# A change to a kernel

A Trainium2 kernel in raw Bass. Each change is traced through the code before it is run; then its result is given, and at the end why.

## The inputs

From the reference program:

~~~python
D_MODEL = 1024
BATCH = 1
SEQ = 256
DEPTH = 2
M_HEADS = 4
M_HEAD_DIM = 128
M_WIDTH = M_HEADS * M_HEAD_DIM
M_CHUNK = 128
CONV_WIDTH = 4
A_HEADS = 8
A_HEAD_DIM = 64
A_WIDTH = A_HEADS * A_HEAD_DIM
MOBA_BLOCK = 256
MOBA_TOPK = 3
Q_CHUNK = 16
REL_BUCKETS = 32
REL_MAX_DIST = 1024
D_FF_DENSE = 2816
N_EXPERTS = 8
TOP_K = 2
D_FF_EXPERT = 3584
N_DENSE = (DEPTH + 1) // 2
N_MOE = DEPTH // 2
EPS = 1e-6
IN_SIZES = (M_WIDTH, M_WIDTH, M_WIDTH, M_WIDTH, M_HEADS, M_HEADS, A_WIDTH, A_WIDTH, A_WIDTH, D_MODEL, D_MODEL)
IN_WIDTH = sum(IN_SIZES)
kernel_name = 'hybrid_mlstm_moba_moe_block'
_drawn_inputs = setup_inputs
def setup_inputs(seed: int = 0) -> dict:
    key = jax.random.key(seed)
    ks = jax.random.split(key, 24)
    f32 = jnp.float32
    def w(k, shape, fan_in):
        return jax.random.normal(k, shape, f32) * (fan_in ** -0.5)
    def gain(k, shape):
        return 1.0 + 0.05 * jax.random.normal(k, shape, f32)
    return {
        'x': jax.random.normal(ks[0], (BATCH, SEQ, D_MODEL), f32),
        'rel_bias': 0.1 * jax.random.normal(ks[1], (REL_BUCKETS, A_HEADS), f32),
        'mix_norm_g': gain(ks[2], (DEPTH, D_MODEL)),
        'w_in': w(ks[3], (DEPTH, D_MODEL, IN_WIDTH), D_MODEL),
        'conv_w': w(ks[4], (DEPTH, CONV_WIDTH, 2 * M_WIDTH), CONV_WIDTH),
        'conv_b': 0.02 * jax.random.normal(ks[5], (DEPTH, 2 * M_WIDTH), f32),
        'igate_b': 0.1 * jax.random.normal(ks[6], (DEPTH, M_HEADS), f32),
        'fgate_b': 3.0 + 3.0 * jax.random.uniform(ks[7], (DEPTH, M_HEADS), f32),
        'mlstm_norm_g': gain(ks[8], (DEPTH, M_WIDTH)),
        'q_norm_g': gain(ks[9], (DEPTH, A_HEAD_DIM)),
        'k_norm_g': gain(ks[10], (DEPTH, A_HEAD_DIM)),
        'w_branch_a': w(ks[11], (DEPTH, M_WIDTH, D_MODEL), M_WIDTH),
        'w_branch_b': w(ks[12], (DEPTH, A_WIDTH, D_MODEL), A_WIDTH),
        'w_out': w(ks[13], (DEPTH, D_MODEL, D_MODEL), D_MODEL),
        'ffn_norm_g': gain(ks[14], (DEPTH, D_MODEL)),
        'dense_w_gate': w(ks[15], (N_DENSE, D_MODEL, D_FF_DENSE), D_MODEL),
        'dense_w_up': w(ks[16], (N_DENSE, D_MODEL, D_FF_DENSE), D_MODEL),
        'dense_w_down': w(ks[17], (N_DENSE, D_FF_DENSE, D_MODEL), D_FF_DENSE),
        'router_w': w(ks[18], (N_MOE, D_MODEL, N_EXPERTS), D_MODEL),
        'expert_w_gate': w(ks[19], (N_MOE, N_EXPERTS, D_MODEL, D_FF_EXPERT), D_MODEL),
        'expert_w_up': w(ks[20], (N_MOE, N_EXPERTS, D_MODEL, D_FF_EXPERT), D_MODEL),
        'expert_w_down': w(ks[21], (N_MOE, N_EXPERTS, D_FF_EXPERT, D_MODEL), D_FF_EXPERT),
    }
def setup_inputs(seed=0):
    import zlib
    import numpy as np
    out = dict(_drawn_inputs(seed))
    spreads = {}
    factors = {'igate_b': 64.0, 'q_norm_g': 4.535, 'k_norm_g': 3.655}
    for name, (base, spread) in spreads.items():
        noise = np.random.default_rng([zlib.crc32(name.encode()), seed]).standard_normal(out[name].shape)
        drawn = base * np.exp(spread * noise) if base else spread * noise
        out[name] = jnp.asarray(drawn.astype(out[name].dtype))
    for name, factor in factors.items():
        out[name] = (out[name] * factor).astype(out[name].dtype)
    return out
~~~

## The kernel

This version passes the check below. Parts that the changes do not touch are left out, as marked.

~~~python
from contextlib import ExitStack
import concourse.bass as bass
from concourse import mybir
F32 = mybir.dt.float32
F32R = mybir.dt.float32r
I32 = mybir.dt.int32
ALU = mybir.AluOpType
ACT = mybir.ActivationFunctionType
AX = mybir.AxisListType.X
P = 128
D = 1024
KT = D // P
S = 256
A = S // P
NL = 2
MH, MD = 4, 128
AH, AD = 8, 64
# ... lines 18 to 20 left out
NE, FE = 8, 3584
EPS = 1e-6
NEG = -1e30
UNIT, PIECE = 2048, 1024
RAW = 6
RING = 14
PARTS, EXPERT_PARTS = 6, 4
AHEAD, EXPERT_AHEAD = 4, 3
CONV_SPLITS = {1: 11, 3: 12, 5: 13, 6: 14, 7: 15}
COLS = 512
MIX = 60
FFD = FD // COLS * 12 + 6
FFE = FE // COLS * 12
FOUR_PARTS = 12
M0 = [0, MIX + FFD]
DN0 = MIX
EX0 = 2 * MIX + FFD
SHORT = EX0 - FOUR_PARTS
UNITS = FFE // 2
assert SHORT % PARTS == 0 and FOUR_PARTS % EXPERT_PARTS == 0 and FFE % EXPERT_PARTS == 0 and UNITS % RING == 0 and FD % COLS == 256
ROUNDS = 2
# ... lines 42 to 52 stand in the diff
Q0, K0, V0, O0, G0 = 0, MW, 2 * MW, 3 * MW, 4 * MW
AQ0 = G0 + 2 * MH
GA0 = AQ0 + 3 * AW
CHUNK_COLS = [Q0, K0, V0, O0, AQ0, AQ0 + AW, AQ0 + 2 * AW] + [GA0 + COLS * i for i in range(4)]
NCH = len(CHUNK_COLS)
# ... lines 58 to 61 left out
def ffn_order(widths):
    order, at = [], 0
    n = len(widths)
    for c in range(n + 1):
        for kind, cc in (("gate", c), ("up", c), ("down", c - 1)):
# ... lines 67 to 71 left out
def expert_chunks(n):
# ... lines 73 to 77 left out
    order, at = [], 0
    for kind, c in kinds:
        pieces = KT if kind in ("gates", "ups") else 4
        order.append((kind, c, at, pieces))
        at += pieces
    return order
# ... lines 84 to 89 stand in the diff
    out += [(kind, "two", i) for i in range(KT // 2) for kind in ("gate", "up")]
    out += [unit for c in FOUR for unit in down(c)]
    out += [(kind, "single", i) for i in range(KT // 4) for kind in ("gate", "up")]
    return out + [unit for c in TWO + (SINGLE,) for unit in down(c)]
def is_narrow(j):
    return j == 0 or j % 2 == 1
def wide_before(j):
    return j // 2 - 1
def narrow_before(j):
    return (j + 1) // 2
DENSE_W = [COLS] * (FD // COLS) + [FD % COLS]
EXPERT_W = [COLS] * (FE // COLS)
def program(nc, x_in, rel_bias, mix_norm_g, w_in, conv_w, conv_b, igate_b, fgate_b, mlstm_norm_g,
            q_norm_g, k_norm_g, w_branch_a, w_branch_b, w_out, ffn_norm_g, dense_gate, dense_up, dense_down,
            router_w, expert_gate, expert_up, expert_down, consts, bucket_hot, bucket_mask, bias_rows, out):
    with ExitStack() as ctx:
# ... lines 106 to 112 left out
        raw = sb("raw", [P, RAW, UNIT])
# ... lines 114 to 120 left out
        toep = sb("toep", [P, AH, S])
# ... lines 122 to 162 left out
        sg = fb("sg", [P, A, COLS])
        act = fb("act", [P, A, COLS])
        ffn.close()
        halves_of.close()
# ... lines 167 to 179 stand in the diff
        ex_lo = eb("ex_lo", [P, 2, 4, P], F32R)
        once_acts = once_of.enter_context(nc.sbuf_tensor("once_acts", [P, UNIT], F32))
        once_of.close()
        ex_act = eb("ex_act", [P, 2, COLS])
# ... lines 184 to 190 stand in the diff
        over_ga = eb("over_ga", [P, UNIT])
        eb("to_gb", [P, 8])
        xn = eb("xn", [P, A, D])
        spread = eb("spread", [P, 2, A, P], F32R)
# ... lines 195 to 197 left out
        x_narrow = eb("x_narrow", [P, KT, NARROW])
        moe.close()
        keys, gates = [table[:, :, i, :] for i in range(2)]
        gated = rbc[:].rearrange("p (a t) -> p a t", a=A)
# ... lines 202 to 228 left out
        pA = ctx.enter_context(nc.psum_tensor("pA", [P, 4, 512], F32))
# ... lines 230 to 241 left out
            names = "abc"[:len(dims)]
            kw_ = {c: d for c, d in zip(names, dims)}
            return bank[:, 0:n].rearrange(f"p ({' '.join(names)}) -> p {' '.join(names)}", **kw_)
        B0, B1, B2, B3 = [pA[:, i, :] for i in range(4)]
        B4, B5, B6, B7 = [pB[:, i, :] for i in range(4)]
# ... lines 247 to 253 stand in the diff
            loaded_before[RAW_RING[(u - EX0 // 2) % RAW]] += 16
        once_loaded = [sem(f"once_loaded{g}") for g in range(len(ONCE))]
        names = ["w_hi_done", "w_lo_done", "w_used",
# ... lines 257 to 268 left out
                 "n_x_ready", "n_used", "n_silu_done", "n_act_done", "n_turn_psum", "n_turned",
                 "logit_psum", "route_exp", "route_sel", "sel_ready", "rank_psum", "pick_ready", "spread_psum", "spread_ready",
                 "gather_psum", "xg_hi_done", "xg_lo_done",
                 "scatter_psum", "block0_done", "added", "yT_hi", "rstd_ready", "xb_psum", "xb_act", "xb_dve", "router_ready", "choose_chain", "plan_ready", "narrow_psum", "narrow_rows",
# ... lines 273 to 294 stand in the diff
                return low_slots[:]
            if name == "parts":
                return once_parts[:, k, :]
# ... lines 298 to 321 left out
        def wait_loaded(eng, m, j):
            if m == 0:
                eng.wait_ge(s["first_landed"], 16)
            elif m < EX0:
                eng.wait_ge(w_loaded[m // 2 % RAW], 16 * (m // 2 // RAW + 1))
            else:
                wait_unit(eng, (m - EX0) // 2, j)
        def wait_unit(eng, u, j):
            n = u - len(once)
            eng.wait_ge(e_loaded[n % RING],
                        loaded_before[n % RING] + 16 * (n // RING + 1) + 16 * (UNITS // RING) * j)
        def wait_first_unit(eng, u):
# ... lines 334 to 336 left out
            else:
                n = ring_of_first[u]
                eng.wait_ge(e_loaded[n % RING], loaded_before[n % RING] + 16 * (n // RING + 1))
# ... lines 340 to 344 left out
        assert sum(n for kind, c, at, n in expert_order) == FFE and len(EXPERT_W) % 2 == 1
        def ends(order):
            return {(k, c): at + n - 1 for k, c, at, n in order}
        def turns(order):
            at = {}
# ... lines 350 to 355 left out
        def chunk_turns(order):
            at_of = {(kind, c): start for kind, c, start, n in order}
            at = {0: at_of["gates", 0] + 1}
# ... lines 359 to 361 left out
            last = max(c for kind, c in at_of if kind == "down")
# ... lines 363 to 365 left out
        def chunk_ends(order):
            at = {}
# ... lines 368 to 377 left out
        def turn_bank(c):
            return (B6, B7)[c % 2] if c else B4
        def load_pair_count(eng):
            eng.wait_ge(s["plan_ready"], 3)
            return eng.value_load(pair_count[0:1, 0:1], min_val=PAIRS, max_val=PAIRS + MORE_PAIRS)
        def n_bank(c):
            return (B0, B1, B4, B5, B6, B7, B1)[c]
        def n_gate(c):
            return slice(NARROW * (c % 2), NARROW * (c % 2) + NARROW)
        def n_up(c):
            return slice(NARROW - NARROW * (c % 2), P - NARROW * (c % 2))
        def n_turn_bank(p):
            return (B3, B0)[p % 2]
        def spaced(bank):
# ... lines 392 to 400 stand in the diff
            for a in range(A):
                sp.dma_start(x[:, a, :], x_in[0, P * a:P * (a + 1), :]).then_inc(s[f"in_x{a}"], 16)
            rows = [(R_FFNG, ffn_norm_g.rearrange("l (k p) -> (l k) p", p=P)),
# ... lines 404 to 406 left out
            def other_constants():
                sp.dma_start(cst[:, 1:8, :], blocks[:, 1:8, :]).then_inc(s["in_rows"], 16)
                sp.wait_ge(s["vec_zero"], 1)
                for r, src in rows:
                    sp.dma_start(vec_rows[r:r + src.shape[0], :], src).then_inc(s["in_rows"], 16)
            def early_slot(u):
                return raw[:, (u - EX0 // 2) % RAW, :]
            def load(u, src, shape):
                if u >= RAW:
                    sp.wait_ge(s["w_lo_done"], 2 * (u - RAW) + 2)
                dst = early_slot(u).rearrange("p (k n) -> p k n", k=shape)
                sp.dma_start(dst, src).then_inc(w_loaded[u % RAW], 16)
# ... lines 419 to 423 left out
            def first_chunk():
                wv = w_in[0].rearrange("(k p) n -> p k n", p=P)
                for q, landed in enumerate((s["first_landed"], w_loaded[0])):
                    sp.dma_start(raw_slot(q).rearrange("p (k n) -> p k n", k=2),
                                 wv[:, 2 * q:2 * q + 2, Q0:Q0 + COLS]).then_inc(landed, 16)
# ... lines 429 to 433 left out
            def halved(w, u, k0):
                wv = w.rearrange("(k p) (h n) -> p h k n", p=P, h=2)
                sp.wait_ge(s["w_lo_done"], 2 * (u - RAW) + 2)
                sp.dma_start(early_slot(u).rearrange("p (h k n) -> p h k n", h=2, k=2),
                             wv[:, :, k0:k0 + 2, :]).then_inc(w_loaded[u % RAW], 16)
            def dense():
                for kind, c, at, n in dense_order:
# ... lines 441 to 447 left out
                        pass
                    elif kind == "down":
                        n_major(dense_down[0], u, 4 * c, 4)
# ... lines 451 to 466 stand in the diff
                name, k, units = ONCE[g]
                if use:
# ... lines 469 to 478 stand in the diff
                    sp.wait_ge(s["w_used"], EX0)
            def slot_free(j, u):
                n = (ring_of_first[u] if j == 0 else UNITS * j + u - len(once)) - RING
                if n < 0:
                    first_free(*RING_SLOTS[n + RING])
# ... lines 484 to 494 stand in the diff
                def narrow_source(kind, c, i):
                    if kind == "down":
                        return down[:, c:c + 1, UNIT * i:UNIT * (i + 1)], 1
# ... lines 498 to 503 stand in the diff
                def wide_source(kind, c, q):
                    if kind == "down":
                        return down[:, c:c + 1, PIECE * q:PIECE * (q + 2)], 1
                    w = gate if kind in ("gate", "gates") else up
# ... lines 508 to 515 stand in the diff
                            dst = unit_half(u, h, True)
                            part_of = src[:, :, PIECE * h:PIECE * (h + 1)] if k == 1 else src[:, k // 2 * h:k // 2 * (h + 1), :]
                            sp.dma_start(dst.rearrange("p (k n) -> p k n", k=max(k // 2, 1)), part_of)\
                                .then_inc(once_loaded[once[u][0]], 16)
                        continue
                    dst = unit_slot(u, j == 0).rearrange("p (k n) -> p k n", k=k)
                    if j == 0 and u in once:
                        once_free(*once[u])
                        sp.dma_start(dst, src).then_inc(once_loaded[once[u][0]], 16)
                    else:
                        n = ring_of_first[u] if j == 0 else u - len(once)
                        slot_free(j, u)
                        sp.dma_start(dst, src).then_inc(e_loaded[n % RING], 16)
            def chosen_expert(j):
                expert(sp.value_load(experts[0:1, j:j + 1], min_val=0, max_val=NE - 1), j)
            for layer in range(NL):
# ... lines 532 to 538 left out
                if layer:
                    expert(0, 0, range(1))
                for half in range(2):
                    k_major(w_branch_a[layer], u + half, COLS * half, COLS)
# ... lines 543 to 556 stand in the diff
            with sp.If(rounds > PAIRS):
                for j in range(NE, JOBS):
                    chosen_expert(j)
            for a in range(A):
                for half in range(2):
                    sp.wait_ge(s["summed" if half else "last_added"], a + 1)
                    cols = slice(512 * half, 512 * (half + 1))
                    sp.dma_start(out[0, P * a:P * (a + 1), cols], x[:, a, cols]).then_inc(s["stored"], 16)
            sp.wait_ge(s["stored"], 64)
        @block.gpsimd
        def _(g):
# ... lines 568 to 579 left out
            for r, src in ((R_QG, q_norm_g), (R_KG, k_norm_g)):
                for half in range(2):
                    g.dma_start(vec_rows[r:r + NL, AD * half:AD * (half + 1)], src).then_inc(s["in_bias"], 16)
# ... lines 583 to 586 left out
            g.dma_start(toep[:], skew).then_inc(s["toep_loaded"], 16)
# ... lines 588 to 608 left out
        def _(pe):
            mm = nc.tensor.matmul
            def piece(m, work, j=0, between=None, block0=None):
                pe.wait_ge(s["w_lo_done"], piece_count(m, j))
                hi, lo = halves_slot(m)
                for g, (o, (lh, ll), cols, first, swap) in enumerate(work):
                    if between and g == between[0]:
                        between[1]()
                    for n, (l, r) in enumerate(((lh, hi), (lh, lo), (ll, hi))):
                        r = r[:, cols[0]:cols[1]]
                        ins = mm(o, r if swap else l, l if swap else r, start=first and n == 0, stop=True,
                                 skip_group_check=True)
                    if g == block0:
                        ins.then_inc(s["block0_done"], 1)
                ins.then_inc(s["w_used"], 1)
            def left(hi, lo, k, a, n=P):
                return hi[:, k, a * n:(a + 1) * n], lo[:, k, a * n:(a + 1) * n]
            def chunk_piece(m, q, cols, banks, hi, lo, tiles, j=0, between=None, by_block=False):
                kn = PIECE // cols
                order = [(i, a) for i in range(kn) for a in range(tiles)]
                if by_block:
                    order = [(i, a) for a in range(tiles) for i in range(kn)]
# ... lines 631 to 643 left out
            mm(B3[:, R_MIXG:R_FFNG], vec_rows[R_MIXG:R_FFNG, :], ident[R_MIXG:R_FFNG, R_MIXG:R_FFNG],
               is_transpose=True, start=True, stop=True, skip_group_check=True).then_inc(s["vec_psum"], 1)
# ... lines 646 to 660 left out
            def narrow(q, wq):
                pe.wait_ge(s["wg_lo_done"], wq)
                for k in range(KT):
                    pe.wait_ge(s["hT_lo_done"], 4 * q + k // 2 + 1)
                    mm(B5[0:16, 0:S], wg[:, k, :], hT_hi[:, k, :], start=(k == 0), stop=True, skip_group_check=True)
                    ins = mm(B5[0:8, 0:S], wg_hi[:, k, :], hT_lo[:, k, :], start=False, stop=True,
                             skip_group_check=True)
# ... lines 668 to 674 left out
            def halves(p4, half):
                return [p4[:, 2 * (1 - half) + a, :] for a in range(A)]
            def mixer(layer):
# ... lines 678 to 783 left out
                def logits(pair):
# ... lines 785 to 788 left out
                    for i in range(2):
                        lanes = slice(AD * i, AD * (i + 1))
                        mm(pB[:, i, 0:P], qaT[lanes, pair, 0:P], kaT[lanes, pair, 0:P], start=True, stop=True,
                           skip_group_check=True)
                    for i in range(2):
                        lanes = slice(AD * i, AD * (i + 1))
                        mm(pB[:, i, P:P + S], qaT[lanes, pair, P:S], kaT[lanes, pair, :], start=False, stop=True,
                           skip_group_check=True).then_inc(s["lg_psum"], 1)
# ... lines 797 to 804 left out
                def weigh(pair):
# ... lines 806 to 809 left out
                    for n, (a, lo, hi) in enumerate(((0, 0, S), (1, P, S))):
                        for i in range(2):
                            h = 2 * pair + i
                            ins = mm(B7[AD * i:AD * (i + 1), c0 + lo:c0 + hi], av[:, a, AD * h:AD * (h + 1)],
                                     PT[i][:, S * n:S * n + hi - lo], start=(pair % 2 == 0 and n == 0), stop=True,
                                     skip_group_check=True)
# ... lines 816 to 897 left out
            def down_half(m, q, half, by_block=False):
                order = [(i, a) for i in range(2) for a in range(A)]
                if by_block:
                    order = [(i, a) for a in range(A) for i in range(2)]
# ... lines 902 to 955 left out
            mm(B7[:, 8:24], block_of(ONES), sel[:, 0:1, :].broadcast_to([P, 2, NE]), start=False, stop=True,
               skip_group_check=True)
# ... lines 958 to 988 left out
            def turn_gated(bank, rows):
                for a in range(A):
                    ins = turn(bank[:, P * a:P * (a + 1)], rows[:, a, :], a == 0)
                ins.then_inc(s["spread_psum"], 1)
            def scatter_wide(n, a):
                pe.wait_ge(s["y_hi_done"], 2 * n + 2)
                pe.wait_ge(s["y_lo_done"], 2 * n + 2)
                pe.wait_ge(s["spread_ready"], n + 1)
                if a:
                    pe.wait_ge(s["added"], 4 * n + 2)
                for half in range(2):
                    cols = slice(512 * half, 512 * (half + 1))
                    mm((B3, B6)[half], spread[:, 0, a, :], y_hi[:, cols], start=True, stop=True, skip_group_check=True)
                    mm((B3, B6)[half], spread[:, 0, a, :], wide_lo[:, cols], start=False, stop=True,
                       skip_group_check=True).then_inc(s["scatter_psum"], 1)
            def scatter_narrow(n, a, banks, kind=1, start=True):
                pe.wait_ge(s["y_hi_done"], 2 * n + 2)
                for part in range(2):
                    if part:
                        pe.wait_ge(s["y_lo_done"], 2 * n + 2)
                    for half in range(2):
                        rows = slice(NARROW * half, NARROW * (half + 1))
                        ins = mm(banks[half], spread[rows, kind, a, :], (y_lo if part else y_hi)[rows, 0:512],
                                 start=part == 0 and (start or half == 0), stop=True, skip_group_check=True)
                        if part:
                            ins.then_inc(s["scatter_psum"], 1)
            def job(j, w):
                pe.wait_ge(s["n_x_ready"], w + 4)
                for kind, c, at, n in expert_order:
                    if kind == "gate":
                        pe.wait_ge(s["silu_done"], D0 + NCX * w)
                    if kind == "up":
                        pe.wait_ge(s["act_done"], D0 + NCX * w)
                    if kind == "gates" and c:
                        pe.wait_ge(s["silu_done"], D0 + NCX * w + 2 * c + 1)
# ... lines 1024 to 1032 left out
                    for q in range(n):
# ... lines 1034 to 1054 left out
                        if at + q in (14, 22):
                            a = (14, 22).index(at + q)
                            pe.wait_ge(s["spread_ready"], j + 1)
                            if a:
                                pe.wait_ge(s["added"], 4 * j - 2)
                            scatter_narrow(j - 1, a, (B6, B7))
                        if at + q == 71:
                            pe.wait_ge(s["spread_ready"], j + 1)
                            pe.wait_ge(s["added"], 4 * j)
# ... lines 1064 to 1070 stand in the diff
                        wait_first_unit(pe, u)
                    return [unit_half(u, h, not behind) for h in range(2)]
                def gate_or_up(kind, c, k, unit_halves, at):
                    rows = n_gate(c) if kind == "gate" else n_up(c)
                    return mm(n_bank(c)[rows, :], x_narrow[:, k, :],
                              unit_halves[at // 2][:, COLS * (at % 2):COLS * (at % 2 + 1)], start=(k == 0), stop=True,
                              skip_group_check=True)
                def gates_ups(name, i):
                    if name == "single":
                        gate, up = unit("gate", name, i), unit("up", name, i)
                        for n in range(4):
                            gate_or_up("gate", SINGLE, 4 * i + n, gate, n)
                            ins = gate_or_up("up", SINGLE, 4 * i + n, up, n)
                        ins.then_inc(s["n_used"], 2)
                        return
                    chunks_, per = (FOUR, 1) if name == "four" else (TWO, 2)
                    for kind in ("gate", "up"):
                        halves_ = unit(kind, name, i)
                        for n in range(per):
# ... lines 1090 to 1095 stand in the diff
                        ins = turn(n_turn_bank(p)[:, P * q:P * (q + 1)], ex_act[:, p % 2, P * q:P * (q + 1)], q == 0)
                    ins.then_inc(s["n_turn_psum"], 1)
                def down(c):
# ... lines 1099 to 1102 left out
                    acts = act_narrow[:, c // 2 % 2, :, n_up(c)]
                    for n in range(2):
# ... lines 1105 to 1110 left out
                        ins.then_inc(s["n_used"], 1)
                if behind:
                    pe.wait_ge(s["n_x_ready"], i + 2)
                if behind == "wide":
                    pe.wait_ge(s["spread_ready"], j)
                for k in range(KT):
                    if not behind:
                        pe.wait_ge(s["n_x_ready"], k // (KT // 2) + 1)
                    gates_ups("four", k)
# ... lines 1120 to 1122 left out
                    if k in (2, 5) and behind:
# ... lines 1124 to 1126 left out
                        else:
                            pe.wait_ge(s["spread_ready"], j)
                            if a:
                                pe.wait_ge(s["added"], 4 * j - 2)
                            scatter_narrow(j - 1, a, (B3, B6), kind=0)
                if behind:
# ... lines 1133 to 1149 stand in the diff
                    if ahead == "wide":
                        gather_pair(j + 1)
                        turn_gated(B3, gated)
                    else:
                        gather_narrow(j + 1, B6)
                        turn_gated(B7, gated)
                down(4)
                turn_acts(3)
                if not ahead:
                    pe.wait_ge(s["spread_ready"], j + 1)
# ... lines 1160 to 1178 left out
        def _(eng):
# ... lines 1180 to 1187 left out
            def split_to(m_end, w=0, j=0):
                while nxt[0] < min(m_end, cap[0]):
                    m = nxt[0]
                    wait_loaded(eng, m, j)
                    parts = EXPERT_PARTS if m >= SHORT + EXPERT_PARTS else PARTS
                    if m >= PARTS:
                        eng.wait_ge(s["w_used"], piece_count(m - parts, w))
# ... lines 1195 to 1197 left out
            def after(m, w=0, j=0):
                split_to(m + 1 + (EXPERT_AHEAD if m >= EX0 else AHEAD), w, j)
                eng.wait_ge(s["w_used"], piece_count(m, w))
# ... lines 1201 to 1242 left out
            def mixer(layer):
# ... lines 1244 to 1317 left out
                def gate(i, func=ACT.Sigmoid):
# ... lines 1319 to 1339 left out
                for h in range(AH):
# ... lines 1341 to 1352 left out
                    f(PT[h % 2], B6[:, 0:384], ACT.Copy).then_inc(s["PT_ready"], 1)
# ... lines 1354 to 1356 left out
                eng.wait_ge(s["lin_evac"], (NCH - 2) * layer + 7)
# ... lines 1358 to 1380 left out
            f(vec[:, R_MIXG:R_FFNG], B3[:, R_MIXG:R_FFNG], ACT.Copy).then_inc(s["vec_ready"], 1)
# ... lines 1382 to 1430 left out
            def output_rows(j):
                eng.wait_ge(s["scatter_psum"], 4 * j)
                eng.wait_ge(s["spread_ready"], j + 1)
# ... lines 1434 to 1436 left out
            def job(j, w):
                cap[0] = EX0 + FFE
                for t in range(FFE):
                    for c in range(NCX):
                        if t == ee["gate", c]:
                            after(EX0 + t, w, j)
                            eng.wait_ge(s["aT_psum"], T0 + NCX * w + max(c - 1, 0))
                            f(grouped(ex_act[:, c % 2]), spaced(w_banks("gate", c)), ACT.Silu).then_inc(s["silu_done"], 1)
# ... lines 1445 to 1448 left out
                after(EX0 + FFE - 1, w, j)
                nxt[0] -= FFE
                output_rows(j)
# ... lines 1452 to 1458 stand in the diff
                      ACT.Silu).then_inc(s["n_silu_done"], 1)
                if ahead == "wide":
                    gathered(j + 1)
# ... lines 1462 to 1464 left out
                eng.wait_ge(s["n_used"], UNITS * (i + 1))
# ... lines 1466 to 1468 left out
                eng.wait_ge(s["spread_ready"], j + 1)
# ... lines 1470 to 1483 left out
        def _(eng):
# ... lines 1485 to 1499 left out
            def after(m, j=0):
                split_to(m + 1 + (EXPERT_AHEAD if m >= EX0 else AHEAD), j)
                eng.wait_ge(s["w_used"], piece_count(m, j))
# ... lines 1503 to 1528 left out
            def narrow_rows(n):
                eng.wait_ge(s["narrow_psum"], n)
                nc.vector.tensor_copy(narrow_sb[:], B5[0:16, 0:S]).then_inc(s["narrow_rows"], 1)
            def mixer(layer):
# ... lines 1533 to 1702 left out
                def part(t, a, half):
# ... lines 1704 to 1738 left out
            def halves(p4, half):
# ... lines 1740 to 1832 left out
            def rank_experts():
                n = NE - 1
                both = plan[:, 64:64 + 2 * n * n].rearrange("p (e m) -> p e m", e=n)
                order = plan[:, 192:192 + n * n].rearrange("p (e m) -> p e m", e=n)
# ... lines 1837 to 1858 left out
            def fill_table():
# ... lines 1860 to 1862 left out
                for r in range(ROUNDS):
                    part = hits[:, :, NE * r:NE * (r + 1)]
# ... lines 1865 to 1898 left out
            def spread_out(n, kind, bank):
                eng.wait_ge(s["spread_psum"], n + 1)
                turned_gates = bank[:, 0:A * P]
                nc.vector.tensor_reduce(slot_gate[:, kind:kind + 1], turned_gates, AX, ALU.add)
                ts(spread[:, kind], bank_as(bank, A, P), 0.0, None, ALU.is_gt).then_inc(s["spread_ready"], 1)
            def output_lo(n, lo, bank, kind, halves_done):
                eng.wait_ge(s["y_hi_done"], 2 * n + halves_done)
                cols = slice(512 * (halves_done - 1), 512 * halves_done) if kind == "wide" else slice(0, 512)
                gate = slot_gate[:, 0:1] if kind in ("wide", "first") else slot_gate[:, 1:2]
# ... lines 1908 to 1917 left out
            def gathered(w, j):
# ... lines 1919 to 1929 left out
                tt(x_narrow[:].rearrange("p (b h) t -> p b h t", h=2), rows, gain, ALU.mult).then_inc(s["n_x_ready"], 1)
# ... lines 1931 to 1959 left out
            def gathered_narrow(j, bank):
                eng.wait_ge(s["gather_psum"], 2 * j + 2)
                gain = vec[:, R_FFNG + KT:R_FFNG + 2 * KT].unsqueeze(2).broadcast_to([P, KT, NARROW])
                tt(x_narrow[:], bank_as(bank, KT, NARROW), gain, ALU.mult).then_inc(s["n_x_ready"], 1)
            def gathered_first(banks):
                for half in range(2):
                    eng.wait_ge(s["gather_psum"], half + 1)
                    k0 = KT // 2 * half
# ... lines 1968 to 1971 left out
            def narrow_job(i, j, behind, ahead, w=0):
# ... lines 1973 to 1975 left out
                def product(c):
                    rows = n_up(c)
                    eng.wait_ge(s["n_silu_done"], NCX * i + c + 1)
                    acts = grouped(ex_act[rows, c // 2 % 2])
                    tt(acts, spaced(n_bank(c)[rows, :]), acts, ALU.mult).then_inc(s["n_act_done"], 1)
# ... lines 1981 to 1997 left out
                for c in TWO:
                    product(c)
                turned(2)
                product(SINGLE)
                if ahead == "wide":
# ... lines 2003 to 2009 stand in the diff
                if ahead == "wide":
                    cap[0] = EX0 + AHEAD
                    split_to(EX0 + AHEAD, w)
# ... lines 2013 to 2066 left out
    return run(nc, [arrays], core_ids=[0]).results[0]["out_dram"]
~~~

## The check

Each version is built for the chip and then run in the instruction-level simulator with its race detector on. The run must end, and the outputs must be finite and agree with the reference within bounds. A version can fail by a data race, a semaphore race, a deadlock, NaN or inf, wrong values, a read of memory that it has not written, or a refusal by the build. The simulator fills memory that was never written with NaN and refuses most reads of bytes that still belong to an earlier tile. The race detector takes semaphore waits and drains, with what follows from them, as order. Queue order serves between TensorE's matmuls and transposes, except in the row-tile case below; on another engine it does not order a compute instruction's write after an earlier compute instruction's read, whatever the distance. It also counts as data races, when nothing orders them, two engines on one PSUM bank and 32-partition quadrant, reads included; two matmuls from different row tiles of one tiling mode into one bank and quadrant; and two Pool instructions in which different Q7 cores both read or both write the same 16 partitions, the cores being counted from each operand's start partition. A wait on an engine's compute instruction covers its earlier compute instructions. Most reads of SBUF or PSUM bytes last written under another tensor's name are refused, padding included.

## Change 1, to the kernel above

~~~diff
--- before.py
+++ after.py
@@ -42,11 +42,12 @@
 THIRD, UNUSED = ROUNDS * NE, ROUNDS * NE + 1
 JOBS = ROUNDS * NE + 2
 CHOOSE = 4
-ACTS, PLACES = 15, 23
-ONCE_UNITS = [("low", 0, 0), ("jT", 0, 2), ("halves", 0, 7), ("acts", 0, ACTS), ("parts", 0, 17), ("parts", 2, 18),
-              ("parts", 1, 19), ("parts", 3, 20), ("ex", 0, 21)]
-ONCE = [(name, k, [u for u in ((u0,) if u0 == ACTS else (u0, u0 + PLACES - (u0 > ACTS))) if u < UNITS])
-        for name, k, u0 in ONCE_UNITS]
+PLACES = 23
+ONCE_UNITS = [("low", 0, 0, 2), ("jT", 0, 1, 2), ("ex", 0, 2, 1), ("acts", 0, 3, 1), ("halves", 0, 5, 2), ("parts", 0, 17, 2),
+              ("parts", 2, 18, 2), ("parts", 1, 19, 2), ("parts", 3, 20, 1)]
+NOT_AGAIN = [u for name, k, u, uses in ONCE_UNITS if uses == 1]
+ONCE = [(name, k, [u0, PLACES + u0 - sum(u < u0 for u in NOT_AGAIN)][:uses]) for name, k, u0, uses in ONCE_UNITS]
+FIRST_ISSUE = [14, 15, 3, 4, 5, 6, 12, 13, 7, 8, 9, 10, 11, 17, 18, 19, 20, 16, 21, *range(22, UNITS)]
 NARROW = P // 2
 PAIRS, MORE_PAIRS = 2, 5
 WIDE_JOBS = 3
@@ -84,6 +85,14 @@
 FOUR, TWO, SINGLE = (0, 1, 2, 3), (4, 5), 6
 TURNS = 4
 def narrow_units():
+    out = [(kind, "four", k) for k in range(KT) for kind in ("gate", "up")]
+    out += [(kind, "three", (h, part)) for h in range(2) for kind in ("gate", "up") for part in range(3)]
+    return out + [("down", c, i) for c in range(FE // COLS) for i in range(2)]
+THREE_K = ((0, 1), (1, 3), (3, 4))
+def narrow_issue():
+    three = [16 + 6 * h + part + 3 * up for h in range(2) for part in range(3) for up in range(2)]
+    return [*range(16), *three, *range(28, UNITS)]
+def first_units():
     def down(c):
         return [("down", c, i) for i in range(2)]
     out = [(kind, "four", k) for k in range(KT) for kind in ("gate", "up")]
@@ -167,13 +176,12 @@
         moe = ExitStack()
         def eb(name, shape, dt=F32):
             return moe.enter_context(nc.sbuf_tensor(name, shape, dt))
-        last_slots = eb("last_slots", [P, 2, UNIT])
+        late = eb("late", [P, 6, UNIT])
         once_of = ExitStack()
         once_jT = once_of.enter_context(nc.sbuf_tensor("once_jT", [P, UNIT], F32))
         once_of.close()
         jT_hi = eb("jT_hi", [P, KT, P], F32R)
         jT_lo = eb("jT_lo", [P, KT, P], F32R)
-        over_hT = eb("over_hT", [P, UNIT])
         once_ex = once_of.enter_context(nc.sbuf_tensor("once_ex", [P, UNIT], F32))
         once_of.close()
         ex_hi = eb("ex_hi", [P, 2, 4, P], F32R)
@@ -184,7 +192,6 @@
         y_lo = once_of.enter_context(nc.sbuf_tensor("y_lo", [P, COLS], F32R))
         once_of.close()
         act_narrow = eb("act_narrow", [P, 2, 4, P])
-        more = eb("more", [P, 3, UNIT])
         once_y = once_of.enter_context(nc.sbuf_tensor("once_y", [P, D], F32))
         once_of.close()
         y_hi = eb("y_hi", [P, D], F32R)
@@ -247,7 +254,7 @@
         def sum_bank(a, half):
             return (B0, B4, B1, B5)[2 * half + a]
         e_loaded = [sem(f"e_loaded{r}") for r in range(RING)]
-        RAW_RING = (5, 8, 9, 10, 11, 12)
+        RAW_RING = tuple(range(1, RAW + 1))
         w_loaded = [e_loaded[RAW_RING[(u - EX0 // 2) % RAW]] for u in range(RAW)]
         loaded_before = [0] * RING
         for u in range(EX0 // 2):
@@ -273,22 +280,21 @@
                  "y_hi_done", "y_lo_done", "last_added", "summed"]
         s = {n: sem(n) for n in names}
         block = ctx.enter_context(nc.Block())
-        RING_SLOTS = ([("over_hT", 0)] + [("more", k) for k in range(3)] + [("toep", 0), ("raw", 0)] +
-                      [("early", k) for k in range(2)] + [("raw", k) for k in range(1, RAW)] + [("over_ga", 0)])
+        RING_SLOTS = ([("toep", 0)] + [("raw", k) for k in range(RAW)] + [("late", k) for k in range(6)] +
+                      [("over_ga", 0)])
         assert len(RING_SLOTS) == RING and all(RING_SLOTS[n] == ("raw", k) for k, n in enumerate(RAW_RING))
         once = {u: (g, use) for g, (name, k, units) in enumerate(ONCE) for use, u in enumerate(units)}
         ring_of_first = {u: n for n, u in enumerate(u for u in range(UNITS) if u not in once)}
         first_of_ring = {n: u for u, n in ring_of_first.items()}
         def ring_slot(kind, k):
-            if kind == "more":
-                return more[:, k, :]
             if kind == "toep":
                 return toep[:].rearrange("p h j -> p (h j)")
             if kind == "raw":
                 return raw[:, k, :]
-            if kind == "early":
-                return last_slots[:, k, :]
-            return over_hT[:] if kind == "over_hT" else over_ga[:]
+            return late[:, k, :] if kind == "late" else over_ga[:]
+        def three_run(kind, h):
+            run = (raw, late)[h][:, 0:3, :] if kind == "gate" else (raw, late)[h][:, 3:6, :]
+            return run.rearrange("p s n -> p (s n)").rearrange("p (k n) -> p k n", k=4)
         def once_slot(u):
             name, k = ONCE[once[u][0]][:2]
             if name == "low":
@@ -392,9 +398,16 @@
             return bank.rearrange("p (j q) -> p q j", q=4)
         def grouped(t):
             return t.rearrange("p (q j) -> p q j", q=4)
-        narrow_order = narrow_units()
-        assert len(narrow_order) == UNITS
-        narrow_at = {unit: u for u, unit in enumerate(narrow_order)}
+        orders = first_units(), narrow_units()
+        assert all(len(order) == UNITS for order in orders)
+        first_at, narrow_at = [{unit: u for u, unit in enumerate(order)} for order in orders]
+        assert all((narrow_at[kind, "three", (h, 0)] - len(once)) % RING == 1 + 6 * h + 3 * (kind == "up")
+                   for kind in ("gate", "up") for h in range(2))
+        def released(j, u):
+            kind, c, i = orders[j > 0][u]
+            if c != "three":
+                return u + 1
+            return narrow_at["gate", "three", (i[0], 0)] + 2 * i[1] + 2
         @block.sync
         def _(sp):
             blocks = consts.rearrange("p (b c) -> p b c", b=8)
@@ -451,16 +464,12 @@
                     else:
                         k_major((dense_gate if kind == "gate" else dense_up)[0], u, COLS * c, DENSE_W[c])
             def first_free(kind, k):
-                if kind == "more" and k < 2:
-                    sp.wait_ge(s["haT_lo_done"], 2 * NL)
-                elif kind in ("more", "toep"):
+                if kind == "toep":
                     sp.wait_ge(s["obT_lo_done"], 2 * NL)
                 elif kind == "raw":
                     sp.wait_ge(s["w_lo_done"], EX0 - 2 * RAW + 2 * k + 2)
-                elif kind == "early":
-                    sp.wait_ge(s["w_used"], SHORT)
-                elif kind == "over_hT":
-                    sp.wait_ge(s["w_used"], M0[1] + 4 * NCH)
+                elif kind == "late":
+                    sp.wait_ge(s["w_used"], (SHORT, M0[1] + 4 * NCH, EX0)[k // 2])
                 else:
                     sp.wait_ge(s["logit_psum"], 1)
             def once_free(g, use):
@@ -469,10 +478,10 @@
                     sp.wait_ge(s["n_used"], units[0] + 1)
                 elif name == "low":
                     return
-                elif name == "halves":
+                elif name in ("halves", "acts"):
                     sp.wait_ge(s["obT_lo_done"], 2 * NL)
-                elif name == "jT":
-                    sp.wait_ge(s["w_used"], M0[1] + 4 * NCH)
+                elif name in ("jT", "ex"):
+                    sp.wait_ge(s["haT_lo_done"], 2 * NL)
                 elif name == "parts":
                     sp.wait_ge(s["w_used"], EX0 - EXPERT_PARTS + 2 * (k % 2) + 2)
                 else:
@@ -484,11 +493,11 @@
                     return
                 owner, at = (0, first_of_ring[n]) if n in first_of_ring else divmod(n + len(once), UNITS)
                 if is_narrow(owner):
-                    sp.wait_ge(s["n_used"], UNITS * narrow_before(owner) + at + 1)
+                    sp.wait_ge(s["n_used"], UNITS * narrow_before(owner) + released(owner, at))
                 else:
                     sp.wait_ge(s["w_lo_done"], EX0 + FFE * wide_before(owner) + 2 * at + 2)
             wide_units = [(kind, c, q) for kind, c, at, n in expert_order for q in range(0, n, 2)]
-            def expert(e, j, part=range(UNITS)):
+            def expert(e, j, part=None):
                 gate, up, down = [w[0][bass.ds(e, 1)] for w in (expert_gate, expert_up, expert_down)]
                 gate, up = [w.rearrange("e (k p) n -> p (e k) n", p=P) for w in (gate, up)]
                 down = down.rearrange("e (c p r) n -> p (e c) (r n)", p=P, r=4)
@@ -498,6 +507,9 @@
                     w = gate if kind == "gate" else up
                     if c == "four":
                         return w[:, i:i + 1, 0:UNIT], 1
+                    if c == "three":
+                        k0, k1 = [KT // 2 * i[0] + k for k in THREE_K[i[1]]]
+                        return w[:, k0:k1, COLS * TWO[0]:], k1 - k0
                     if c == "two":
                         return w[:, 2 * i:2 * i + 2, COLS * TWO[0]:COLS * SINGLE], 2
                     return w[:, 4 * i:4 * i + 4, COLS * SINGLE:], 4
@@ -508,8 +520,17 @@
                     if kind in ("gates", "ups"):
                         return w[:, q:q + 2, COLS * (2 * c + 1):COLS * (2 * c + 3)], 2
                     return w[:, 2 * q:2 * q + 4, COLS * c:COLS * (c + 1)], 4
-                for u in part:
-                    src, k = narrow_source(*narrow_order[u]) if is_narrow(j) else wide_source(*wide_units[u])
+                for u in part or (narrow_issue() if is_narrow(j) else range(UNITS)):
+                    unit = orders[j > 0][u]
+                    src, k = narrow_source(*unit) if is_narrow(j) else wide_source(*wide_units[u])
+                    if is_narrow(j) and unit[1] == "three":
+                        n = u - len(once)
+                        slot_free(j, u)
+                        if unit[2][1] == 1:
+                            slot_free(j, u + 1)
+                        k0, k1 = THREE_K[unit[2][1]]
+                        sp.dma_start(three_run(unit[0], unit[2][0])[:, k0:k1, :], src).then_inc(e_loaded[n % RING], 16)
+                        continue
                     if in_halves(u, j == 0):
                         once_free(*once[u])
                         for h in range(2):
@@ -543,14 +564,14 @@
                 for half in range(2):
                     k_major(w_branch_b[layer], u + 2 + half, COLS * half, COLS)
                 if layer:
-                    expert(0, 0, (3, 4))
+                    expert(0, 0, (1, 2))
                 wv = w_out[layer].rearrange("(k p) n -> p k n", p=P)
                 for i in range(2):
                     for half in range(2):
                         load(u + 4 + 2 * i + half, wv[:, 4 * i:4 * i + 4, COLS * half:COLS * (half + 1)], 4)
                 if layer == 0:
                     dense()
-            expert(0, 0, [1, 2, *range(5, ACTS), *range(ACTS + 1, PLACES - 1), ACTS, *range(PLACES - 1, UNITS)])
+            expert(0, 0, FIRST_ISSUE)
             rounds = load_pair_count(sp)
             for j in range(1, NE):
                 chosen_expert(j)
@@ -1064,7 +1085,7 @@
                             turn_gated(B1, next_gated)
             def narrow_job(i, j, behind, ahead):
                 def unit(kind, c, n):
-                    u = narrow_at[kind, c, n]
+                    u = (narrow_at if behind else first_at)[kind, c, n]
                     if behind:
                         wait_unit(pe, u, j)
                     else:
@@ -1090,6 +1111,19 @@
                             for m, c in enumerate(chunks_):
                                 ins = gate_or_up(kind, c, per * i + n, halves_, len(chunks_) * n + m)
                         ins.then_inc(s["n_used"], 1)
+                def gates_ups_three(k):
+                    h, kk = divmod(k, KT // 2)
+                    part = (kk + 1) // 2
+                    runs = {}
+                    for kind in ("gate", "up"):
+                        wait_unit(pe, narrow_at[kind, "three", (h, part)], j)
+                        runs[kind] = three_run(kind, h)[:, kk, :]
+                    for kind, c in (("gate", 4), ("gate", 5), ("up", 4), ("up", 5), ("gate", 6), ("up", 6)):
+                        at = COLS * (c - TWO[0])
+                        ins = mm(n_bank(c)[n_gate(c) if kind == "gate" else n_up(c), :], x_narrow[:, k, :],
+                                 runs[kind][:, at:at + COLS], start=(k == 0), stop=True, skip_group_check=True)
+                    if kk:
+                        ins.then_inc(s["n_used"], 2)
                 def turn_acts(p):
                     pe.wait_ge(s["n_act_done"], NCX * i + min(2 * p + 2, NCX))
                     for q in range(4):
@@ -1133,17 +1167,24 @@
                     pe.wait_ge(s["added"], 4 * j)
                 if behind != "wide":
                     pe.wait_ge(s["spread_ready"], j + 1)
-                for k in range(KT // 2):
-                    gates_ups("two", k)
-                    if k in (1, 2):
-                        turn_acts(k - 1)
+                if behind:
+                    for k in range(KT):
+                        gates_ups_three(k)
+                        if k in (2, 4):
+                            turn_acts(k // 2 - 1)
+                else:
+                    for k in range(KT // 2):
+                        gates_ups("two", k)
+                        if k in (1, 2):
+                            turn_acts(k - 1)
                 down(0)
                 down(1)
                 turn_acts(2)
                 down(2)
                 down(3)
-                for k in range(KT // 4):
-                    gates_ups("single", k)
+                if not behind:
+                    for k in range(KT // 4):
+                        gates_ups("single", k)
                 if ahead:
                     pe.wait_ge(s["n_turned"], TURNS * i + 3)
                     pe.wait_ge(s["spread_ready"], j + 1)
@@ -1452,7 +1493,9 @@
             def narrow_job(i, j, behind, ahead, w=0):
                 for c in range(NCX):
                     last = ("up", "four", KT - 1) if c in FOUR else ("up", "two", 3) if c in TWO else ("up", "single", 1)
-                    eng.wait_ge(s["n_used"], UNITS * i + narrow_at[last] + 1)
+                    if behind and c not in FOUR:
+                        last = ("up", "three", (1, 2))
+                    eng.wait_ge(s["n_used"], UNITS * i + (narrow_at if behind else first_at)[last] + 1)
                     if c >= 4:
                         eng.wait_ge(s["n_turn_psum"], TURNS * i + c // 2 - 1)
                     f(grouped(ex_act[n_up(c), c // 2 % 2]), spaced(n_bank(c)[n_gate(c), :]),
@@ -2003,7 +2046,7 @@
                     gathered(w, j + 2)
                     spread_out(j + 1, 0, B3)
                 if ahead == "narrow":
-                    eng.wait_ge(s["n_used"], UNITS * i + narrow_at["up", "single", 1] + 1)
+                    eng.wait_ge(s["n_used"], UNITS * i + first_at["up", "single", 1] + 1)
                     gathered_narrow(j + 1, B6)
                     spread_out(j + 1, 1, B7)
                 turned(3)
~~~

### Trace

1. The hunks, in order.
   - Constants: a new `ONCE_UNITS` with use counts, and `FIRST_ISSUE`.
   - Unit orders: `narrow_units` gains "three" units; the old order becomes `first_units`.
   - SBUF: `late` [P,6,UNIT] replaces `last_slots`, `over_hT` and `more`; jT, ex and acts move.
   - `RAW_RING` becomes 1..6; `RING_SLOTS` and `ring_slot` are redrawn and `three_run` is added.
   - `released` is added; `first_free`, `once_free` and `slot_free` change.
   - SP: "three" sources, multi-slot loads and new issue lists.
   - PE: `gates_ups_three` replaces "two" and "single" when `behind`.
   - ACT: `n_used` targets change; DVE: its `n_used` target is taken from `first_at`.

2. Counts. FFE = 84, UNITS = 42, EX0 = 186, SHORT = 174. `NOT_AGAIN` = [2, 3, 20]. The once units are 0/23, 1/24, 2, 3, 5/26, 17/38, 18/39, 19/40 and 20, which is 15. So `ring_of_first` has 27 entries: 4→0, 6..16→1..11, 21→12, 22→13, 25→14, 27→15, 28..37→16..25, 41→26. Units 0, then (1, 2), then `FIRST_ISSUE` (3..41) cover every unit once.

3. Space and overlay. The old sizes 16 + 8 + 24 KiB equal the new 48 KiB, so `y_hi` and what follows keep their offsets. Is every moved region waited for as before?
   - late 0–1 (0–16 KiB) wait for SHORT, as `last_slots` did.
   - late 2–3 (16–32) wait for `M0[1] + 4 * NCH`, as jT and `over_hT` did.
   - late 4–5 (32–48) wait for EX0, as ex and acts did.
   - jT and ex (48–64) wait for `haT_lo_done`, as more 0–1 did.
   - acts (64–72) waits for `obT_lo_done`, as more 2 did.
   
   Each region keeps its guard.

4. Can `ex_act` overwrite `once_acts` early? Unit 3 lies there, and the first Silu waits for `n_used` 16, after units 0..15. No.

5. Raw handover. Early units 87..92 map to raw 0..5. `first_free` asks `w_lo_done` 186-12+2 = 176 for raw 0, which is unit 87's 2*87+2. The assertion on `RAW_RING` holds with raw at ring positions 1..6.

6. SP order in job 0. Unit 23 waits for `n_used` 1, 24 for 2, 25 (ring 14, toep, owner unit 4) for 5, 26 for 6, 27 for 7, 37 (owner 16) for 17, 38 for 18 and 41 (owner 21) for 22. The counts rise with the PE's consumption, so no cycle appears.

7. Ring counts in job 1. Unit 0: n = -15, ring 13, wait 16*(-2+1)+48 = 32, the second load after unit 22. Unit 13: ring 12, wait 48, the third after 21 and 41. Both are right.

8. The three-slot runs. Gate h=0 is units 16, 17, 18 on rings 1, 2, 3 (raw 0..2); up h=0 is 19..21 on raw 3..5; h=1 uses late 0..2 and 3..5. A run holds 6144 = 4 × 1536 elements. Part 1 spans [1536, 4608), touching all three slots. Does it overwrite a live slot? Slot 0 was awaited for part 0, and `slot_free(j, u)` and `slot_free(j, u + 1)` cover slots 1 and 2. Their owners are units of the same job's "four" phase.

9. Release. `n_used` rises by 2 at kk = 1, 2, 3, reaching 18, 20, 22 for h=0. Slot 0 ends inside k1 (18), slot 1 inside k2 (20), slot 2 with k3 (22). `released` gives exactly these, and h=1 gives 24, 26, 28. The next tenant, unit 30, waits for 18. The PE waits for parts 0, 1, 1, 2 at kk = 0..3. Loads and reuse are ordered.

10. PSUM banks in the new loop. `n_bank` is (B0, B1, B4, B5, B6, B7, B1), so chunk 6 shares B1 with chunk 1. Chunk 6 used to be computed by `gates_ups("single", k)` after `turn_acts(2)` and `down(3)`. `turn_acts(2)` waits for `n_act_done` NCX*i+6, so chunk 1's Silu and product were finished. Now `("gate", 6), ("up", 6)` run at every k, starting at k=0, with `start=(k == 0)`.

11. Who reads B1 then? ACT runs Silu from `n_bank(1)[n_gate(1)]` (partitions 64–127) after `n_used` reaches 16 in the job, that is after the last "four" unit. DVE's `product(1)` then reads `n_bank(1)[n_up(1)]` (0–63). Chunk 6 writes gate to 0–63 and up to 64–127, so it overwrites both operands.

12. Does a wait stand between? After the "four" loop a `behind` job prints `added` ≥ 4*j and, unless behind wide, `spread_ready` ≥ j+1. The first `turn_acts(0)`, with `n_act_done` ≥ 2, comes at k=2, after k=0 and k=1 have both written B1. The waits inside `gates_ups_three` are on `e_loaded`; those loads depend on `n_used` of the "four" units, not on Silu or product.

13. Could `spread_ready` or `added` cover it? For job 1, `spread_ready` ≥ 2 comes from `spread_out(j + 1, 1, B7)` in job 0's DVE code, before job 1's products. `added` ≥ 4 concerns the previous job's scatter, issued on the PE at k=2 and k=5 of "four". The second scatter waits for `added` ≥ 4j-2, so the first additions must precede any product, since Silu needs k=7. The DVE lines placing the last additions against the products are left out. Only additions after `product(1)` would close the gap, and no printed line shows that.

14. TensorE queue order does not bind ACT or DVE. The Trainium skill's PSUM page says engines on one bank and quadrant must be semaphore-guarded by bank and quadrant, reads included. Placing chunk 6 last within each k only adds time.

15. Other consumers. Chunks 4–6 Silu waits for `n_used` 28, the end of the "three" phase. `turn_acts(1)` to B0 at k=4 waits for four products, so B0 is safe. `down` keeps its order.

16. Weighing. Slot bookkeeping, overlays and semaphore counts close. The open access is the k=0 write of chunk 6 into B1 in job 1 while ACT and DVE still read chunk 1 there, with no printed order. The expected first failure is a PSUM data race; stale or overwritten values would be only its consequence. The remaining doubt is the unprinted DVE placement of `added`.

Verdict before the run: it fails with a data race (chance of passing: 15 in 100).

### Result

The version failed with a data race.

~~~text
PsumBankConflict: PSUM bank conflict (core 0): PE WRITE(pA) and the earlier DVE READ(pA) both use PSUM bank 1, partitions 0-31, and nothing orders them: the earlier instruction is DVE instruction #699 and engine PE is only synchronized with DVE instructions through #681.
Prior Instruction I-13728 : DVE TensorTensor wait:S[n_silu_done]>=9 out=[dt.float32@ex_act_set:[[1024, 64], [1, 512]]] in=[dt.float32@pA_set+512:[[2048, 64], [1, 4], [4, 128]], dt.float32@ex_act_set:[[1024, 64], [1, 512]]] op=AluOpType.mult  update:S[n_act_done]++1
Current Instruction I-7515 :  PE Matmult out=[dt.float32@pA_set+512:[[2048, 64], [1, 512]]] in=[dt.float32@raw_set+1024:[[12288, 128], [1, 512]], dt.float32@x_narrow_set:[[512, 128], [1, 64]]] start_tensor_calc=True stop_tensor_calc=True tile_size=(128, 64) tile_position=(0, 0) 
~~~

## Trying a fix

Steps 10 to 12 found it. The DVE read, instruction #699 waiting for `n_silu_done` 9 = 7*1+1+1, is `product(1)` of job 1, on B1 partitions 0-63. The PE write is chunk 6's gate at k=0, placed there by `gates_ups_three`. It needs `n_act_done` at `NCX * i + 2` first.

~~~diff
--- before.py
+++ after.py
@@ -1120,4 +1120,6 @@
                         runs[kind] = three_run(kind, h)[:, kk, :]
                     for kind, c in (("gate", 4), ("gate", 5), ("up", 4), ("up", 5), ("gate", 6), ("up", 6)):
+                        if k == 0 and c == SINGLE and kind == "gate":
+                            pe.wait_ge(s["n_act_done"], NCX * i + 2)
                         at = COLS * (c - TWO[0])
                         ins = mm(n_bank(c)[n_gate(c) if kind == "gate" else n_up(c), :], x_narrow[:, k, :],
~~~

The second product of the job follows chunk 1's Silu, so one wait covers both readers of B1, and the chunk 6 up write follows in queue order. `turn_acts(0)` asks for the same count at k=2, so a cycle is unlikely: the Silu needs only the four-phase `n_used`. The remaining risk is a second fault behind this one, such as a left-out DVE wait in `turned` tied to the old unit order, or the run overlays. Chance of passing: 80 in 100.

The patched version passed the check.

The passing run bears out the cause. The wait on `n_act_done` cures the fault: `product(1)` itself waits for chunk 1's Silu, so the B1 readers on both engines are ordered. That `product(1)` makes the job's second increment rests on left-out DVE lines; `turn_acts(0)` asks for the same count, and the passing run agrees. At k=0 the matmuls of chunks 4 and 5 are still issued before the wait; those of k=1 and k=2, which had no wait for that product ahead of them, now follow it. The feared second fault did not appear. The patched version was not run on a chip.

## Why change 1 failed

The deciding rule, from the check and the Trainium skill's PSUM page, is that two engines on one bank and quadrant need a semaphore order. Before the change, the wait for six products in `turn_acts(2)` stood ahead of the "single" loop and protected B1.

A chip can go wrong too: the write can destroy chunk 1's sums before they are read, and where the two accesses coincide the page reports a collision error and wrong reads.

The trace in hindsight. The forecast was right, by the right cause. Steps 10 to 12 decided it. The recounted ring numbers, `n_used` releases and run offsets agree with the code.

Step 3's "Each region keeps its guard" holds: the printed sizes, with `ex_act` at 40 KiB and `act_narrow` at 44, put the old `more` at 48 KiB.

Step 13's doubt about unprinted `added` lines is settled by the message: no order reached the read. Step 11's ACT side is likely the same hazard, but the message names only DVE.

To carry over. When accumulation into a reused PSUM bank is moved earlier in a loop, find the semaphore wait that used to separate it from the bank's previous readers, and check that it, or another wait that gives the same order, still precedes the first new write into the bank.
